# First weight panel of the opening feed-forward loaded, split and consumed in two halves, with new PE warm-up counts

A Trainium2 kernel in raw Bass, reviewed for correctness before it was run.

## The reference

~~~python
import math
import jax, jax.numpy as jnp
from jax import lax
import numpy as np
D_MODEL = 1024
BATCH = 1
SEQ = 512
DEPTH = 1
POOL_WIDTH = D_MODEL // 2
POOL_WINDOWS = (2, 4, 8, 16)
N_POOL_GROUPS = len(POOL_WINDOWS)
POOL_GROUP = POOL_WIDTH // N_POOL_GROUPS
HEAD_DIM = 64
N_HEADS = (D_MODEL // 2) // HEAD_DIM
N_KV = 2
HEADS_PER_KV = N_HEADS // N_KV
Q_WIDTH = N_HEADS * HEAD_DIM
KV_WIDTH = N_KV * HEAD_DIM
CMP_STRIDE = 16
CMP_BLOCK = 2 * CMP_STRIDE
CMP_HIDDEN = 4 * HEAD_DIM
SLC_BLOCK = 64
N_SELECT = 16
WINDOW = 512
Q_BLOCK = SLC_BLOCK
ALIBI_MAX = 8.0
MIX_SIZES = (POOL_WIDTH, Q_WIDTH, KV_WIDTH, KV_WIDTH, KV_WIDTH, KV_WIDTH, KV_WIDTH, KV_WIDTH, 3 * N_HEADS, 2 * D_MODEL)
MIX_IN = sum(MIX_SIZES)
V_SLOTS = (3, 5, 7)
D_FF = 2816
ALPHA = (2.0 * DEPTH) ** 0.25
BETA = (8.0 * DEPTH) ** -0.25
LN_EPS = 1e-5
NEG = -1e30
FORCE = 1e9
kernel_name = 'hybrid_pool_nsa_macaron_block'
def layer_norm(x, g, b):
    xf = x.astype(jnp.float32)
    mu = jnp.mean(xf, axis=-1, keepdims=True)
    var = jnp.mean(jnp.square(xf - mu), axis=-1, keepdims=True)
    return ((xf - mu) * lax.rsqrt(var + LN_EPS) * g + b).astype(x.dtype)
def swiglu(h, w_in, w_out):
    gate, up = jnp.split(h @ w_in, 2, axis=-1)
    return (jax.nn.silu(gate) * up) @ w_out
def masked_softmax(s, mask):
    p = jax.nn.softmax(jnp.where(mask, s, NEG), axis=-1)
    return jnp.where(mask, p, 0.0)
def alibi_slopes(n_heads):
    return (2.0 ** (-ALIBI_MAX * np.arange(1, n_heads + 1) / n_heads)).astype(np.float32)
def cmp_to_slc_overlap(n_cmp, n_slc):
    start = np.arange(n_cmp)[:, None] * CMP_STRIDE
    blk = np.arange(n_slc)[None, :] * SLC_BLOCK
    return ((start < blk + SLC_BLOCK) & (start + CMP_BLOCK > blk)).astype(np.float32)
def pool_mixer(u, pool_w, pool_scale):
    b_, s_, p_ = u.shape
    uf = u.astype(jnp.float32)
    cs = jnp.concatenate([jnp.zeros((b_, 1, p_), jnp.float32), jnp.cumsum(uf, axis=1)], axis=1)
    t = jnp.arange(s_)
    means = []
    for gi, w in enumerate(POOL_WINDOWS):
        csg = cs[:, :, gi * POOL_GROUP:(gi + 1) * POOL_GROUP]
        lo = jnp.maximum(t + 1 - w, 0)
        cnt = (t + 1 - lo).astype(jnp.float32)
        means.append((csg[:, 1:] - csg[:, lo]) / cnt[None, :, None])
    pooled = jnp.stack(means, axis=2)
    delta = (pooled - uf.reshape(b_, s_, N_POOL_GROUPS, POOL_GROUP)).astype(u.dtype)
    mixed = jnp.einsum('bsgc,gcd->bsgd', delta, pool_w)
    return mixed.reshape(b_, s_, p_) * pool_scale
def compress(k, pos, w1, w2):
    b_, g_, s_, d_ = k.shape
    kc = k.reshape(b_, g_, s_ // CMP_STRIDE, CMP_STRIDE, d_)
    blocks = jnp.concatenate([kc[:, :, :-1], kc[:, :, 1:]], axis=3) + pos
    blocks = blocks.reshape(b_, g_, -1, CMP_BLOCK * d_)
    return jax.nn.gelu(blocks @ w1) @ w2
def nsa_attention(q, k_cmp, v_cmp, k_slc, v_slc, k_win, v_win, g_nsa,
                  cmp_pos_k, cmp_k_w1, cmp_k_w2, cmp_pos_v, cmp_v_w1, cmp_v_w2):
    b_, s_, _ = q.shape
    dt = q.dtype
    f32 = jnp.float32
    q = (q * HEAD_DIM ** -0.5).reshape(b_, s_, N_KV, HEADS_PER_KV, HEAD_DIM).transpose(0, 2, 3, 1, 4)
    to_kv = lambda a: a.reshape(b_, s_, N_KV, HEAD_DIM).transpose(0, 2, 1, 3)
    k_cmp, v_cmp, k_slc, v_slc, k_win, v_win = [to_kv(a) for a in (k_cmp, v_cmp, k_slc, v_slc, k_win, v_win)]
    gates = jax.nn.sigmoid(g_nsa).reshape(b_, s_, N_KV, HEADS_PER_KV, 3).transpose(0, 2, 3, 1, 4)
    kc = compress(k_cmp, cmp_pos_k, cmp_k_w1, cmp_k_w2)
    vc = compress(v_cmp, cmp_pos_v, cmp_v_w1, cmp_v_w2)
    n_cmp = kc.shape[2]
    n_slc = s_ // SLC_BLOCK
    n_sel = min(N_SELECT, n_slc)
    ks_blk = k_slc.reshape(b_, N_KV, n_slc, SLC_BLOCK, HEAD_DIM)
    vs_blk = v_slc.reshape(b_, N_KV, n_slc, SLC_BLOCK, HEAD_DIM)
    pad = ((0, 0), (0, 0), (WINDOW, 0), (0, 0))
    kw_pad = jnp.pad(k_win, pad)
    vw_pad = jnp.pad(v_win, pad)
    slopes = jnp.asarray(alibi_slopes(N_HEADS)).reshape(N_KV, HEADS_PER_KV)[None, :, :, None, None]
    cmp_end = jnp.arange(n_cmp) * CMP_STRIDE + CMP_BLOCK - 1
    overlap = jnp.asarray(cmp_to_slc_overlap(n_cmp, n_slc))
    bi = jnp.arange(b_)[:, None, None, None]
    gi = jnp.arange(N_KV)[None, :, None, None]
    blk_ids = jnp.arange(n_slc)
    in_blk = jnp.arange(SLC_BLOCK)
    win_off = jnp.arange(WINDOW + Q_BLOCK) - WINDOW
    m_sel = n_sel * SLC_BLOCK
    def query_block(qb):
        q0 = qb * Q_BLOCK
        t = q0 + jnp.arange(Q_BLOCK)
        qq = lax.dynamic_slice_in_dim(q, q0, Q_BLOCK, axis=3)
        dist = (t[:, None] - cmp_end[None, :]).astype(f32)
        s = jnp.einsum('bghqd,bgnd->bghqn', qq, kc, preferred_element_type=f32)
        p_cmp = masked_softmax(s - slopes * dist, dist >= 0)
        o_cmp = jnp.einsum('bghqn,bgnd->bghqd', p_cmp.astype(dt), vc)
        imp = jnp.einsum('bghqn,nj->bgqj', p_cmp, overlap)
        cur = t // SLC_BLOCK
        forced = (blk_ids[None, :] == 0) | (blk_ids[None, :] == cur[:, None]) | (blk_ids[None, :] == cur[:, None] - 1)
        future = blk_ids[None, :] > cur[:, None]
        score = jnp.where(future, NEG, jnp.where(forced, FORCE, imp))
        _, idx = lax.top_k(score, n_sel)
        k_sel = ks_blk[bi, gi, idx].reshape(b_, N_KV, Q_BLOCK, m_sel, HEAD_DIM)
        v_sel = vs_blk[bi, gi, idx].reshape(b_, N_KV, Q_BLOCK, m_sel, HEAD_DIM)
        pos = (idx[..., None] * SLC_BLOCK + in_blk).reshape(b_, N_KV, Q_BLOCK, m_sel)
        dist = (t[:, None] - pos).astype(f32)[:, :, None]
        s = jnp.einsum('bghqd,bgqmd->bghqm', qq, k_sel, preferred_element_type=f32)
        p = masked_softmax(s - slopes * dist, dist >= 0)
        o_slc = jnp.einsum('bghqm,bgqmd->bghqd', p.astype(dt), v_sel)
        kw = lax.dynamic_slice_in_dim(kw_pad, q0, WINDOW + Q_BLOCK, axis=2)
        vw = lax.dynamic_slice_in_dim(vw_pad, q0, WINDOW + Q_BLOCK, axis=2)
        sp = q0 + win_off
        dist = t[:, None] - sp[None, :]
        valid = (dist >= 0) & (dist < WINDOW) & (sp[None, :] >= 0)
        s = jnp.einsum('bghqd,bgkd->bghqk', qq, kw, preferred_element_type=f32)
        p = masked_softmax(s - slopes * dist.astype(f32), valid)
        o_win = jnp.einsum('bghqk,bgkd->bghqd', p.astype(dt), vw)
        g = lax.dynamic_slice_in_dim(gates, q0, Q_BLOCK, axis=3)
        return g[..., 0:1] * o_cmp + g[..., 1:2] * o_slc + g[..., 2:3] * o_win
    out = lax.map(query_block, jnp.arange(s_ // Q_BLOCK))
    return out.transpose(1, 0, 4, 2, 3, 5).reshape(b_, s_, Q_WIDTH)
def token_mixer(h, w_mix_in, pool_w, pool_scale, cmp_pos_k, cmp_k_w1, cmp_k_w2, cmp_pos_v, cmp_v_w1, cmp_v_w2,
                w_branch_a, w_branch_b, w_mix_out):
    z = h @ w_mix_in
    splits = np.cumsum(MIX_SIZES)[:-1].tolist()
    u_pool, q, k_cmp, v_cmp, k_slc, v_slc, k_win, v_win, g_nsa, g_br = jnp.split(z, splits, axis=-1)
    y_a = pool_mixer(u_pool, pool_w, pool_scale) @ w_branch_a
    y_b = nsa_attention(q, k_cmp, v_cmp, k_slc, v_slc, k_win, v_win, g_nsa,
                        cmp_pos_k, cmp_k_w1, cmp_k_w2, cmp_pos_v, cmp_v_w1, cmp_v_w2) @ w_branch_b
    g_a, g_b = jnp.split(jax.nn.sigmoid(g_br), 2, axis=-1)
    return (g_a * y_a + g_b * y_b) @ w_mix_out
def setup_inputs(seed: int = 0) -> dict:
    key = jax.random.key(seed)
    keys = jax.random.split(key, 40)
    cnt = [0]
    def nrm(shape, scale):
        k = keys[cnt[0]]
        cnt[0] += 1
        return jax.random.normal(k, shape, jnp.float32) * scale
    L, D = DEPTH, D_MODEL
    col_scale = np.concatenate([np.full((n,), BETA if i in V_SLOTS else 1.0) for i, n in enumerate(MIX_SIZES)])
    col_scale = jnp.asarray((col_scale * D ** -0.5).astype(np.float32))
    return {
        'x': nrm((BATCH, SEQ, D), 1.0),
        'c': nrm((BATCH, D), 1.0),
        'ln_in_g': 1.0 + nrm((D,), 0.02),
        'ln_in_b': nrm((D,), 0.02),
        'w_ada': nrm((L, D, 9 * D), D ** -0.5),
        'b_ada': nrm((L, 9 * D), 0.02),
        'ffn1_w_in': nrm((L, D, 2 * D_FF), D ** -0.5),
        'ffn1_w_out': nrm((L, D_FF, D), BETA * D_FF ** -0.5),
        'ln1_g': 1.0 + nrm((L, D), 0.02),
        'ln1_b': nrm((L, D), 0.02),
        'w_mix_in': nrm((L, D, MIX_IN), 1.0) * col_scale,
        'pool_w': nrm((L, N_POOL_GROUPS, POOL_GROUP, POOL_GROUP), POOL_GROUP ** -0.5),
        'pool_scale': 1.0 + nrm((L, POOL_WIDTH), 0.1),
        'cmp_pos_k': nrm((L, CMP_BLOCK, HEAD_DIM), 0.02),
        'cmp_k_w1': nrm((L, CMP_BLOCK * HEAD_DIM, CMP_HIDDEN), (CMP_BLOCK * HEAD_DIM) ** -0.5),
        'cmp_k_w2': nrm((L, CMP_HIDDEN, HEAD_DIM), CMP_HIDDEN ** -0.5),
        'cmp_pos_v': nrm((L, CMP_BLOCK, HEAD_DIM), 0.02),
        'cmp_v_w1': nrm((L, CMP_BLOCK * HEAD_DIM, CMP_HIDDEN), (CMP_BLOCK * HEAD_DIM) ** -0.5),
        'cmp_v_w2': nrm((L, CMP_HIDDEN, HEAD_DIM), CMP_HIDDEN ** -0.5),
        'w_branch_a': nrm((L, POOL_WIDTH, D), BETA * POOL_WIDTH ** -0.5),
        'w_branch_b': nrm((L, Q_WIDTH, D), BETA * Q_WIDTH ** -0.5),
        'w_mix_out': nrm((L, D, D), BETA * D ** -0.5),
        'ln2_g': 1.0 + nrm((L, D), 0.02),
        'ln2_b': nrm((L, D), 0.02),
        'ffn2_w_in': nrm((L, D, 2 * D_FF), D ** -0.5),
        'ffn2_w_out': nrm((L, D_FF, D), BETA * D_FF ** -0.5),
        'ln3_g': 1.0 + nrm((L, D), 0.02),
        'ln3_b': nrm((L, D), 0.02),
    }
def reference(x, c, ln_in_g, ln_in_b, w_ada, b_ada, ffn1_w_in, ffn1_w_out, ln1_g, ln1_b,
              w_mix_in, pool_w, pool_scale, cmp_pos_k, cmp_k_w1, cmp_k_w2, cmp_pos_v, cmp_v_w1, cmp_v_w2,
              w_branch_a, w_branch_b, w_mix_out, ln2_g, ln2_b, ffn2_w_in, ffn2_w_out, ln3_g, ln3_b):
    x = layer_norm(x, ln_in_g, ln_in_b)
    c_act = jax.nn.silu(c)
    for l in range(DEPTH):
        ada = (c_act @ w_ada[l] + b_ada[l]).reshape(c.shape[0], 3, 3, D_MODEL)
        mod = lambda i, j: ada[:, i, j][:, None, :]
        h = x * (1.0 + mod(0, 1)) + mod(0, 0)
        x = layer_norm(ALPHA * x + 0.5 * mod(0, 2) * swiglu(h, ffn1_w_in[l], ffn1_w_out[l]), ln1_g[l], ln1_b[l])
        h = x * (1.0 + mod(1, 1)) + mod(1, 0)
        y = token_mixer(h, w_mix_in[l], pool_w[l], pool_scale[l], cmp_pos_k[l], cmp_k_w1[l], cmp_k_w2[l],
                        cmp_pos_v[l], cmp_v_w1[l], cmp_v_w2[l], w_branch_a[l], w_branch_b[l], w_mix_out[l])
        x = layer_norm(ALPHA * x + mod(1, 2) * y, ln2_g[l], ln2_b[l])
        h = x * (1.0 + mod(2, 1)) + mod(2, 0)
        x = layer_norm(ALPHA * x + 0.5 * mod(2, 2) * swiglu(h, ffn2_w_in[l], ffn2_w_out[l]), ln3_g[l], ln3_b[l])
    return x
_drawn_inputs = setup_inputs
def setup_inputs(seed=0):
    import zlib
    import numpy as np
    out = dict(_drawn_inputs(seed))
    spreads = {}
    factors = {'ln_in_g': 2.737,
     'ln_in_b': 2.95,
     'b_ada': 4.96,
     'ln1_g': 2.98,
     'ln1_b': 2.849,
     'pool_scale': 5.365,
     'cmp_pos_k': 8.0,
     'cmp_k_w1': 8.0,
     'cmp_k_w2': 8.0,
     'cmp_pos_v': 22.978,
     'cmp_v_w1': 2.961,
     'cmp_v_w2': 2.676,
     'ln2_g': 2.809,
     'ln2_b': 2.878,
     'ln3_g': 7.892,
     'ln3_b': 8.716}
    for name, (base, spread) in spreads.items():
        noise = np.random.default_rng([zlib.crc32(name.encode()), seed]).standard_normal(out[name].shape)
        drawn = base * np.exp(spread * noise) if base else spread * noise
        out[name] = __import__('jax').numpy.asarray(drawn.astype(out[name].dtype))
    for name, factor in factors.items():
        out[name] = (out[name] * factor).astype(out[name].dtype)
    return out
~~~

## The kernel before

This version passed the check below.

Parts that the change does not touch are left out, as marked.

~~~python
import math
from contextlib import ExitStack
import numpy as np
import concourse.bass as bass
from concourse import mybir
F32 = mybir.dt.float32
F32R = mybir.dt.float32r
ALU = mybir.AluOpType
ACT = mybir.ActivationFunctionType
AX = mybir.AxisListType
P = 128
D = 1024
T = 512
KT = D // P
TT = T // P
F = 2816
FT = F // P
HEADS, HEAD = 8, 64
GROUPS = 2
HPG = HEADS // GROUPS
STRIDE = 16
N_CMP = T // STRIDE - 1
CPAD = 32
HID_T = 2
PAIRS = 16
WINDOWS = (2, 4, 8, 16)
NEG = -1e30
EPS = 1e-5
ALPHA = 2.0 ** 0.25
GELU_A, GELU_B = math.sqrt(2.0 / math.pi), 0.044715
OUT_SPLIT = (8, 7, 7)
IN_PANELS = 2 * FT
OUT_PANELS = 3 * KT
MIX = ["kc", "vc", "u0", "u1", "u2", "u3", "gate", "q0", "q1", "q2", "q3", "kslc", "kwin",
       "vslc", "poolw", "vwin"]
MIX8 = [n for n in MIX if n != "poolw"]
MIX_BANK = {n: i if i < 8 else i % 2 for i, n in enumerate(MIX8)}
B_FFN1 = 0
B_MIX = B_FFN1 + IN_PANELS + OUT_PANELS
B_BRANCH = B_MIX + len(MIX)
B_MIXOUT = B_BRANCH + 3 * KT
B_FFN2 = B_MIXOUT + KT
N_PANELS = B_FFN2 + IN_PANELS + OUT_PANELS
P_GATE = B_MIX + MIX.index("gate")
assert B_MIX % 4 == 0 and B_FFN2 % 4 == 0
C_BADA, C_LNG, C_LNB, C_PSCALE, C_C = 0, 72, 104, 136, 140
N_COLS = 148
LNS = 4
P_OFF = [0, 128, 384, 768]
P_LEN = 1280
PAIR_UNITS = [(j, br) for j in range(HPG) for br in range(2)]
NPU = len(PAIR_UNITS)
TURNS = [(0, (0, 1)), (1, (0, 1)), (3, (0,)), (3, (1,)), (2, (0,)), (2, (1,))]
TURN_BANK = [4, 5, 7]
PT_T = 3 * P
PT_LEN = 13 * P
O_BANK = 6
FIRST = 6
HALF = T // 2
GROUP = 4
LATE = {1: [7], 2: [5, 6, 7], 3: [7]}
GROUP_BANK = {1: [0, 1, 2, 3], 2: [2, 3, 4, 5]}
SUM_BANK = 6
ROW_BANK = {1: [7, 5], 2: [7, 1], 3: [7]}
LOW_BANK = {1: 4, 2: 0}
SUMS_AT, ROWS_AT = ((4, 1), (4, 2)), (13, 5)
Z0 = {1: 0, 2: 7, 3: 12}
ZH0 = {1: 0, 2: 2, 3: 8}
S0 = {1: 0, 2: 7, 3: 14}
QA0 = {1: 0, 2: 6, 3: 10}
Q0 = {1: 0, 2: 7, 3: 12}
LOW_DVE = [[0, 5], [0]]
LOW_POOL = [[k for k in range(KT) if k not in LOW_DVE[h]] for h in range(2)]
FIRST_LOADS = [("a", 0), ("p", 0), ("a", 1), ("p", 1), ("a", 2), ("a", 3), ("p", 2), ("a", 4), ("a", 5), ("p", 3),
               ("a", 6), ("a", 7), ("p", 4), ("p", 5), ("p", 6)]
FIRST_SPLITS = [[1], [2], [3], [4], [5], [6], [], []]
SPLITS_DVE = 6
AHEAD = 2
WARM, WARM_SUMS, WARM_AGAIN = 6, 2, 4
SQ_ACT = [2, 4, 6]
SQ_DVE = [m for m in range(KT) if m not in SQ_ACT]
LAST_SUMS_AT, LAST_MEAN_AT, LAST_ROWS_AT = 5, 9, 13
LAST_POOL = [4, 5, 6, 7]
LAST_DVE = [m for m in range(KT) if m not in LAST_POOL]
BACK_BANK = [5, 6, 7, 4, 0, 2, 1, 3]
SBUF_BASE = 16512
O_X = SBUF_BASE
O_HHI = O_X + 4 * KT * T
O_HLO = O_HHI + 4 * KT * T
O_RAW = O_HLO + 4 * KT * T
O_WHI = O_RAW + 2 * 4096
O_WLO = O_WHI + 4 * 4096
O_ADARAW = O_WLO + 4 * 4096
O_ACC = O_ADARAW + 3 * 2048
O_SCR = O_ACC + 3 * 4096
O_REGION = O_SCR + 4 * 2048
O_CONST = O_REGION + 2 * FT * 4 * T
MORE_LOADS = {B_MIX: 1, B_MIX + 1: 1, B_MIX + 2: 1, B_MIX + 3: 1,
              B_FFN2: 2, B_FFN2 + 1: 1, B_FFN2 + 2: 2, B_FFN2 + 3: 1, B_FFN2 + 4: 3, B_FFN2 + 5: 3}
def loads_of(p):
    return p // 2 + 1 + sum(n for q, n in MORE_LOADS.items() if q <= p and (p - q) % 2 == 0)
def late_loads(base, odd):
    return base // 2 + 1 + sum(n for q, n in MORE_LOADS.items() if q < base + 6 and (q - odd) % 2 == 0)
def part(h):
    return slice(HALF * h, HALF * h + HALF)
def low_ready(L, h, k):
    if k in LOW_DVE[h]:
        return "dve", len(LOW_DVE[0] + LOW_DVE[1]) * (L - 1) + len(LOW_DVE[0]) * h + LOW_DVE[h].index(k) + 1
    return "pool", len(LOW_POOL[0] + LOW_POOL[1]) * (L - 1) + len(LOW_POOL[0]) * h + LOW_POOL[h].index(k) + 1
def need(eng, sem, value):
    if not isinstance(value, int) or value > 0:
        eng.wait_ge(sem, value)
def build(nc, xT, cols, ada_w, ada1, ffn_in, ffn_out, mix_w, pool_w, branch_w, mixout_w,
          w1, w2, pos, ident_in, dist_in, cbias_in, cmask_in, icnt_in, out):
    with ExitStack() as ctx:
        def at(name, shape, offset, dt=F32):
            return nc.alloc_sbuf_tensor_at(name, shape, dt, offset=offset)
        ctx.enter_context(nc.sbuf_tensor("whole", [P, 53200], F32))
        X = at("X", [P, KT, T], O_X)
        h_hi = at("h_hi", [P, KT, T], O_HHI, F32R)
        h_lo = at("h_lo", [P, KT, T], O_HLO, F32R)
        raw = at("raw", [P, 2, 1024], O_RAW)
# ... lines 123 to 134 left out
        R = O_REGION
# ... lines 136 to 141 left out
        V = at("V", [P, 2, TT, P], R + 12288)
# ... lines 143 to 145 left out
        PT = at("PT", [P, 2, 2, PT_LEN], O_ADARAW)
# ... lines 147 to 155 left out
        G = at("G", [P, TT, 24], R + 55808)
# ... lines 157 to 172 left out
        VC = at("VC", [P, P], o + 1024)
        colv = at("colv", [P, N_COLS], o + 1536)
        ada = at("ada", [P, 72], o + 2144)
        mod = at("mod", [P, 6, 8], o + 2432)
        cact = at("cact", [P, 8], o + 2624)
        posv = at("posv", [P, 2, PAIRS], o + 2688)
        w2s = at("w2s", [P, 2, HID_T, HEAD], o + 2816)
        icnt = at("icnt", [P, 4, 16], o + 3840)
        kcB = at("kcB", [P, 2 * N_CMP], o + 4096)
        st = at("st", [P, 8, TT], o + 4352)
        colp = at("colp", [P, 24], o + 4480)
        inv = at("inv", [P, 4], o + 4576)
        fold = at("fold", [P, P], o + 4608)
        folded = at("folded", [P, 3, 32], o + 5120)
        assert o + 5504 <= 229376
        blocked = at("blocked", [P, 1024], O_SCR + 4096)
        psum = ctx.enter_context(nc.psum_tensor("psum", [P, 8, T], F32))
        def bank(n, w=T):
            return psum[:, n, 0:w]
        def sem(name):
            return ctx.enter_context(nc.semaphore(name))
        raw_landed = [sem(f"raw_landed{i}") for i in range(2)]
        ada_landed = [sem(f"ada_landed{i}") for i in range(3)]
        ada0_landed = [sem(f"ada0_landed{i}") for i in range(KT)]
        x_landed = [sem(f"x_landed{i}") for i in range(4)]
        ident_landed = sem("ident_landed")
        const_landed = sem("const_landed")
        cols_landed = sem("cols_landed")
        mixc_landed = sem("mixc_landed")
        out_stored = sem("out_stored")
        split_hi = sem("split_hi")
        split_done = sem("split_done")
        panels_used = sem("panels_used")
        memset_done = sem("memset_done")
        c_tanh = sem("c_tanh")
        ada_used = sem("ada_used")
        ada_acc_start = sem("ada_acc_start")
        ada_cols = sem("ada_cols")
        ada_taken = sem("ada_taken")
        ada_blocked = sem("ada_blocked")
        ada_folded = sem("ada_folded")
        fold_made = sem("fold_made")
        dve_chain = sem("dve_chain")
        act_chain = sem("act_chain")
        s_added = sem("s_added")
        q_added = sem("q_added")
        sq_done = sem("sq_done")
        x_squared = sem("x_squared")
        x_squared_act = sem("x_squared_act")
        h0_made = sem("h0_made")
        h0_hi = sem("h0_hi")
# ... lines 224 to 321 left out
        ADA_BASE = {1: 0, "mix": 48, 2: 96}
        N_ADA = {1: 6, "mix": 6, 2: 2}
        ADA_CHUNK = {1: 2, "mix": 5, 2: 8}
        ADA_SLOT = {1: [0, 0, 0], "mix": [16, 16, 16], 2: [32, 32, 32]}
# ... lines 326 to 333 left out
        def _(sp):
            def panel(p, src, width=1024, slot=None):
                need(sp, split_done, p - 1)
                sp.dma_start(raw[:, slot, 0:width], src).then_inc(raw_landed[slot], 16)
            def ada_unit(phase, step, q):
                u = ADA_BASE[phase] + N_ADA[phase] * step + q
                need(sp, ada_used, u - (2 if N_ADA[phase] == 6 else 1))
                col = (ADA_CHUNK[phase] + q // 2) * 1024 + (q % 2) * 512
                sp.dma_start(ada_raw[:, q % 3, :], ada_w[step, :, col:col + 512]).then_inc(
                    ada_landed[q % 3], 16)
            def feed_forward(n):
# ... lines 345 to 355 left out
                if n == 2:
                    for p in range(GROUP):
                        need(sp, split_done, base + p - 1)
                        for i in range(2):
                            q, left = 6 * (2 * p + i), GROUP
                            while left:
                                w = min(left, 8 - q % 8)
                                to = (GROUP * (i + 1) - left) * P
                                sp.dma_start(raw[:, p % 2, to:to + w * P],
                                             ffn_in[n - 1, q // 16, q // 8 % 2, :, q % 8 * P:(q % 8 + w) * P]).then_inc(
                                    raw_landed[p % 2], 16)
                                q, left = q + w, left - w
                    for p in range(GROUP, 6):
                        need(sp, split_done, base + p - 1)
                        for i in range(4):
                            q = 6 * (4 * (p - GROUP) + i) + GROUP
                            sp.dma_start(raw[:, p % 2, 2 * i * P:(2 * i + 2) * P],
                                         ffn_in[n - 1, q // 16, q // 8 % 2, :, q % 8 * P:(q % 8 + 2) * P]).then_inc(
                                raw_landed[p % 2], 16)
                for p in range(7 if n == 1 else 6, 8):
                    panel(base + p, ffn_in[n - 1, p // 2, p % 2, :, :], slot=p % 2)
                if n == 2:
                    sp.wait_ge(h_low_dve, low_ready(2, 1, 0)[1])
                    sp.wait_ge(h_low_pool, low_ready(2, 1, 7)[1])
                step(0, True, False)
                with sp.Fori(1, KT) as it:
                    step(it, True)
                with sp.Fori(KT, FT // 2 - 1) as it:
                    step(it, False)
                ob = base + IN_PANELS
                with sp.Fori(0, 2) as it:
                    for m4 in range(4):
                        off = 0
                        for j, kn in enumerate(OUT_SPLIT):
                            i = 3 * m4 + j
                            panel(ob + 12 * it + i,
                                  ffn_out[n - 1, 4 * it + m4, :, off * P:(off + kn) * P],
                                  width=kn * P, slot=i % 2)
                            off += kn
            for i in range(4):
                sp.dma_start(X[:, 2 * i:2 * i + 2, :], xT[:, 2 * i:2 * i + 2, :]).then_inc(
                    x_landed[i], 16)
            sp.dma_start(colv[:, :], cols[:, :]).then_inc(cols_landed, 16)
            sp.dma_start(ident[:, :], ident_in[:, :]).then_inc(ident_landed, 16)
            for kind, i in FIRST_LOADS:
                if kind == "p":
                    panel(i, ffn_in[0, i // 2, i % 2, :, :], slot=i % 2)
                else:
                    sp.dma_start(ada_first[i][:, :, :], ada1[i, :, :, :]).then_inc(ada0_landed[i], 16)
            sp.dma_start(posv[:, :, :], pos[:, :, :]).then_inc(const_landed, 16)
            sp.dma_start(w2s[:, :, :, :], w2[:, :, :, :]).then_inc(const_landed, 16)
            sp.dma_start(icnt[:, :, :], icnt_in[:, :, :]).then_inc(const_landed, 16)
            feed_forward(1)
            k8 = 0
            for i, name in enumerate(MIX):
                p = B_MIX + i
                if name == "poolw":
                    panel(p, pool_w[:, :], width=512, slot=p % 2)
                elif i < GROUP:
                    need(sp, split_done, p - 1)
                    for k in range(2 * i, 2 * i + 2):
                        at_ = GROUP * (k % 2) * P
                        sp.dma_start(raw[:, p % 2, at_:at_ + GROUP * P].rearrange("p (m c) -> p m c", c=P),
                                     mix_w[0:GROUP, :, k * P:(k + 1) * P].rearrange("m p c -> p m c")).then_inc(
                            raw_landed[p % 2], 16)
                    k8 += 1
                else:
                    panel(p, mix_w[k8, :, :], slot=p % 2)
                    k8 += 1
            def branch_panel(i):
# ... lines 426 to 429 left out
            for i in range(5):
                branch_panel(i)
            sp.wait_ge(o_made, NPU - 1)
            for i in range(3 * KT):
                if i >= 3:
# ... lines 435 to 441 left out
            for i, m in enumerate(range(KT)):
                sp.wait_ge(first_half_out, i + 1)
                sp.dma_start(out[m, :, part(0)], X[:, m, part(0)]).then_inc(out_stored, 16)
            for i in range(KT // 2):
                sp.wait_ge(last_act, i + 1)
                sp.wait_ge(last_dve, i + 1)
                sp.dma_start(out[2 * i:2 * i + 2, :, part(1)].rearrange("m p t -> p m t"),
                             X[:, 2 * i:2 * i + 2, part(1)]).then_inc(out_stored, 16)
            sp.wait_ge(out_stored, 16 * (KT + KT // 2))
        @block.gpsimd
        def _(gp):
            gp.memset(ones[:, :], 1.0).then_inc(memset_done, 1)
            gp.memset(cpad[:, :, :], 0.0).then_inc(memset_done, 1)
            gp.memset(inv[:, 0:2], 0.5 / D)
            gp.memset(inv[:, 2:4], 1.0 / D).then_inc(memset_done, 1)
            def split(p, slot):
                gp.wait_ge(split_hi, p + 1)
                gp.tensor_tensor(w_lo[:, slot, :], raw[:, slot % 2, :], w_hi[:, slot, :].bitcast(F32),
                                 ALU.subtract).then_inc(split_done, 1)
            def splits(start, end):
                head, tail = -(-start // 4), end // 4
# ... lines 463 to 473 left out
            def whole_h():
                gp.wait_ge(h_low_dve, low_ready(1, 1, 0)[1])
                gp.tensor_tensor(hh[:, 0, :], h_hi[:, 0, :].bitcast(F32), h_lo[:, 0, :].bitcast(F32), ALU.add)
                gp.wait_ge(split_hi, P_GATE + 1)
                gp.tensor_tensor(hh[:, 5, part(0)], h_hi[:, 5, part(0)].bitcast(F32), h_lo[:, 5, part(0)].bitcast(F32),
                                 ALU.add).then_inc(split_done, 1)
            def alibi(j, heads=(0, 1)):
                if j >= 2:
                    gp.wait_ge(shifted, 16 * (j - 1))
                if j == 1:
                    gp.wait_ge(v_turned, 2)
                for hd in heads:
                    gp.tensor_scalar(abias[j % 2][:, hd, :], dist[:, :], 2.0 ** -(HPG * hd + j + 1), None,
                                     ALU.mult).then_inc(bias_made, 1)
            def normalize(u):
                for t in range(TT - 1):
                    gp.wait_ge(scales_made, 3 * u + 1 + t // 2)
                    for hd in range(2):
                        n = 8 * u + 2 * t + hd
                        pr = Pr[:, u % 2, hd, P_OFF[t]:P_OFF[t] + P * (t + 1)]
                        gp.tensor_scalar(pr, pr, pscl[:, n:n + 1], None, ALU.mult).then_inc(probs_pool, 1)
            def low(L, h, m):
                gp.wait_ge(h_hi_done, 8 + 16 * (L - 1) + 8 * h + m + 1)
                gp.tensor_tensor(h_lo[:, m, part(h)], hh[:, m, part(h)], h_hi[:, m, part(h)].bitcast(F32),
                                 ALU.subtract).then_inc(h_low_pool, 1)
            for L, end in ((1, B_MIX), (2, B_FFN2)):
                if L == 1:
                    split(0, 0)
                    gp.wait_ge(split_done, 1 + SPLITS_DVE)
                    splits(1 + SPLITS_DVE, end + 3)
                if L == 2:
                    splits(start, P_GATE)
                    whole_h()
                    splits(P_GATE + 1, B_MIX + MIX.index("kwin") + 1)
                    gp.wait_ge(mixc_landed, 16 * 5)
                    alibi(0)
                    splits(B_MIX + MIX.index("kwin") + 1, B_BRANCH)
                    normalize(0)
                    alibi(1)
                    splits(B_BRANCH, B_BRANCH + 2)
                    for u in range(1, NPU):
                        normalize(u)
                        if u < 5:
                            alibi((u + 3) // 2, ((u + 1) % 2,))
                        elif u < 7:
                            split(B_BRANCH + u - 3, (B_BRANCH + u - 3) % 4)
                    splits(B_BRANCH + 4, end + 3)
                for m in (1, 2, 3, 4):
                    low(L, 0, m)
                split(end + 3, 3)
                for m in (6, 7):
                    low(L, 0, m)
# ... lines 526 to 528 left out
            splits(start, N_PANELS)
            gp.wait_ge(rows_copied, 3)
            for m in LAST_POOL:
                gp.tensor_tensor(X[:, m, part(0)], X[:, m, part(0)], scr[:, 3, 0:HALF],
                                 ALU.subtract).then_inc(pool_centred, 1)
            gp.wait_ge(rows_copied, 4)
            for i, m in enumerate(LAST_POOL):
                gp.wait_ge(pool_centred, i + 1)
                gp.tensor_tensor(X[:, m, part(0)], X[:, m, part(0)], scr[:, 3, HALF:], ALU.mult).then_inc(pool_xhat, 1)
        @block.tensor
        def _(pe):
# ... lines 540 to 544 left out
            def panel_over_h(p, wslot, b, h_wait=None):
                pe.wait_ge(split_done, p + 1)
                for k in range(KT):
                    if h_wait is not None:
# ... lines 549 to 667 left out
            def group(L):
                p0 = (B_MIX, B_FFN2)[L - 1]
                for h in range(2):
                    for k in range(KT):
# ... lines 672 to 676 left out
                        if h == 0 and k % 2 == 0:
                            pe.wait_ge(split_done, p0 + k // 2 + 1)
                        for m in range(GROUP):
                            ins = product(psum[:, GROUP_BANK[L][m], part(h)], k // 2, GROUP * (k % 2) + m,
                                          h_hi[:, k, part(h)], h_lo[:, k, part(h)], k == 0, k == KT - 1)
                        if h == 1 and k % 2 == 1:
                            ins.then_inc(panels_used, 1)
                        if h == 0:
                            beside(L, 1, k)
            def feed_forward(n):
                base, cb = in_base(n), chunk_base(n)
                def chunk(it, c2, b, taken=None):
                    c = 2 * it + c2
                    need(pe, hidden_made, cb + c - 1 if taken is None else taken)
                    for gu in range(2):
                        panel_over_h(base + 2 * c + gu, 2 * c2 + gu, b + gu)
                if n == 1:
                    for i in range(FIRST * KT):
                        k, m = divmod(i, FIRST)
                        if m == (0 if k else 1) and k + 1 < KT:
                            first_modulation_cols(k + 1)
                        if m == (0 if k else 3) and k + AHEAD < KT:
                            first_modulation_rows(k + AHEAD)
                        if m == 0:
                            pe.wait_ge(h_split, k + 1)
                        if i in (2, 3):
                            pe.wait_ge(rows_copied, i - 1)
                        if i % 8 == 0:
                            pe.wait_ge(split_done, base + i // 8 + 1)
                        ins = product(bank(m), (i // 8) % 4, i % 8, h_hi[:, k, :], h_lo[:, k, :], k == 0, k == KT - 1)
                        if i % 8 == 7:
                            ins.then_inc(panels_used, 1)
                    chunk(1, 1, 6, 0)
                    chunk(2, 0, 0, cb + 1)
                    chunk(2, 1, 2, cb + 2)
                else:
                    group(2)
                    pe.wait_ge(xhat_done, 40)
                    for k in range(KT):
                        if k % 4 == 0:
                            pe.wait_ge(split_done, base + GROUP + k // 4 + 1)
                        for gu in range(2):
                            ins = product(bank(gu), k // 4, 2 * (k % 4) + gu, h_hi[:, k, :], h_lo[:, k, :],
                                          k == 0, k == KT - 1)
                        if k % 4 == 3:
                            ins.then_inc(panels_used, 1)
                    chunk(1, 1, 6, 0)
                    chunk(2, 0, 0, cb + 3)
                    chunk(2, 1, 2, cb + 2)
                with pe.Fori(3, FT // 2) as it:
                    chunk(it, 0, 0)
                    chunk(it, 1, 2)
                ob = base + IN_PANELS
                zb = Z0[1 if n == 1 else 3]
                def out_tiles(it):
                    if it == 0:
                        sum_modulation(6, N_ADA[n] // 2, 3 if n == 1 else 7)
                    for m4 in range(3 if it == 1 else 4):
# ... lines 735 to 738 left out
                        for j, kn in enumerate(OUT_SPLIT):
                            i = 3 * m4 + j
                            pe.wait_ge(split_done, ob + 12 * it + i + 1)
                            if it == 0 and m4 == 0:
                                pe.wait_ge(act_split, cb + k + kn)
# ... lines 744 to 751 left out
                for h in range(2):
                    pe.wait_ge(z_done, zb + 6 + h)
                    k = 0
                    for j, kn in enumerate(OUT_SPLIT):
                        if h == 0:
                            pe.wait_ge(split_done, ob + 21 + j + 1)
                        for kk in range(kn):
                            ins = product(psum[:, 5 - h, part(h)], 1 + j, kk, act_hi[:, k, part(h)],
# ... lines 760 to 800 left out
            def gate_columns():
                pe.wait_ge(split_done, P_GATE + 1)
                for k in range(KT):
                    q = 32 * (k % 4)
# ... lines 805 to 886 left out
            p = pidx["poolw"]
            pe.wait_ge(split_done, p + 1)
            pe.wait_ge(pool_split, 4)
            for g in range(4):
# ... lines 891 to 972 left out
            for m in range(KT):
# ... lines 974 to 983 left out
                if m == 0:
                    weigh(NPU - 1)
                pe.wait_ge(split_done, p + 1)
                for k in range(4):
                    product(bank(b + 2), p % 4, k, pool_hi[:, k, :], pool_lo[:, k, :], k == 0, k == 3)
# ... lines 989 to 995 left out
            for m in range(LATE[2][0]):
                p = B_MIXOUT + m
                if m >= 2:
                    pe.wait_ge(z_done, Z0[2] + m - 1)
                pe.wait_ge(split_done, p + 1)
                for k in range(KT):
                    if m == 0:
# ... lines 1003 to 1007 left out
            for h in range(2):
                for i, m in enumerate(LATE[2]):
# ... lines 1010 to 1014 left out
                    if h == 0:
                        pe.wait_ge(split_done, p + 1)
                    for k in range(KT):
                        ins = product(psum[:, (m + h) % 2, part(h)], p % 4, k, mixed_hi[:, k, part(h)],
# ... lines 1019 to 1025 left out
        def _(act):
            chain = [0]
            def link(ins):
                chain[0] += 1
                ins.then_inc(act_chain, 1)
                act.wait_ge(act_chain, chain[0])
            def split(p, slot, filled):
                act.wait_ge(raw_landed[slot % 2], 16 * filled)
                need(act, panels_used, p - 3)
                if isinstance(p, int) and p == P_GATE:
                    act.activation(gate_w[:, :].rearrange("p (k c) -> p k c", c=32),
                                   raw[:, slot % 2, :].rearrange("p (k c) -> p k c", c=P)[:, :, 0:32],
                                   ACT.Copy).then_inc(split_hi, 1)
                    return
                act.activation(w_hi[:, slot, :], raw[:, slot % 2, :], ACT.Copy).then_inc(split_hi, 1)
            todo = [0]
            def split_before(used):
                while todo[0] < min(used + 3, N_PANELS):
                    p = todo[0]
                    split(p, p % 4, loads_of(p))
                    todo[0] += 1
            def wait_used(used):
                split_before(used)
                act.wait_ge(panels_used, used)
            def square(L, m):
                act.wait_ge(z_done, Z0[L] + m + 1)
                if m >= 2:
                    act.wait_ge(q_added, QA0[L] + max(m - 2, 1))
                act.activation(scr[:, 2 + m % 2, :], X[:, m, :], ACT.Square).then_inc(sq_done, 1)
            def first_row(k):
                act.wait_ge(first_rows, k + 1)
                act.activation(arow[:, k, :], psum[:, 6 + k % 2, 0:2 * P],
                               ACT.Copy).then_inc(first_rows_taken, 1)
            def norm():
                act.wait_ge(var_done, 1)
                act.activation(psum[:, 4, HALF + 24:HALF + 28], psum[:, 4, HALF + 20:HALF + 24],
                               ACT.Sqrt).then_inc(std_done, 1)
                first_row(0)
                split(0, 0, 1)
                def make_h(m):
                    act.wait_ge(xhat_done, m)
                    act.wait_ge(first_mod, m + 1)
                    act.activation(hbuf[:, m, :], X[:, m, :], ACT.Identity,
                                   bias=mod[:, 1, m:m + 1], scale=mod[:, 0, m:m + 1]).then_inc(h_made, 1)
                def make_hi(m):
                    act.wait_ge(h_made, m)
                    act.activation(h_hi[:, m, :], hbuf[:, m, :], ACT.Copy).then_inc(h_hi_done, 1)
                act.wait_ge(scaled, 1)
                act.activation(scr[:, 2, :], bank(2), ACT.Copy).then_inc(rows_copied, 1)
                act.wait_ge(first_mod, 1)
                for h in range(2):
                    act.wait_ge(h0_made, h + 1)
                    act.activation(h_hi[:, 0, part(h)], psum[:, 4 + h, part(h)], ACT.Identity,
                                   bias=mod[:, 1, 0:1]).then_inc(h_hi_done if h else h0_hi, 1)
                act.activation(scr[:, 3, :], bank(3), ACT.Copy).then_inc(rows_copied, 1)
                first_row(1)
                todo[0] = 1
                for m in range(KT):
                    for p in FIRST_SPLITS[m]:
                        split(p, p % 4, loads_of(p))
                        todo[0] += 1
                    if m + 1 < KT:
                        make_h(m + 1)
                        make_hi(m + 1)
                    if m + AHEAD < KT:
                        first_row(m + AHEAD)
                act.wait_ge(mod_ready, 1)
                for m in range(KT):
                    scale_x(0, m)
            def scale_x(L, m):
                act.wait_ge(xhat_done, (8, 24, 40)[L])
                act.activation(X[:, m, :], X[:, m, :], ACT.Identity,
                               bias=mod[:, 3, m:m + 1], scale=mod[:, 2, m:m + 1]).then_inc(x_scaled, 1)
            def square_half(L, i, h):
# ... lines 1100 to 1106 left out
            def norm_halves(L):
# ... lines 1108 to 1117 left out
                def make(h, m):
# ... lines 1119 to 1122 left out
                    act.wait_ge(h_made, 7 + 14 * (L - 1) + 7 * h + m)
                    act.activation(h_hi[:, m, part(h)], to, ACT.Copy).then_inc(h_hi_done, 1)
                for i in range(late):
                    square_half(L, i, 0)
# ... lines 1127 to 1145 left out
                if L == 1:
                    act.wait_ge(panels_used, B_MIX)
                    act.dma_start(w1k[:, :, :], w1[0, :, :, :]).then_inc(mixc_landed, 16)
                    act.dma_start(w1v[:, :, :], w1[1, :, :, :]).then_inc(mixc_landed, 16)
# ... lines 1150 to 1162 left out
            def last_norm():
# ... lines 1164 to 1174 left out
                for i in range(2):
                    act.wait_ge(rows_ready, 2 * 3 + 1 + i)
                    act.activation(scr[:, 3, part(i)], psum[:, (5, 7)[i], part(i)], ACT.Copy).then_inc(rows_copied, 1)
                act.wait_ge(mod_ready, 4)
                for m in range(5):
# ... lines 1180 to 1198 left out
            def feed_forward(n):
                base, cb = in_base(n), chunk_base(n)
                def chunk(it, c2, b=None):
                    c = 2 * it + c2
                    if not (isinstance(c, int) and c == 0):
                        act.wait_ge(hidden_made, cb + c)
                        act.activation(act_hi[:, c - 1, :] if isinstance(c, int) else
                                       act_hi[:, bass.ds(c - 1, 1), :].rearrange("p o t -> p (o t)"),
                                       scr[:, 1 - c2, :], ACT.Copy).then_inc(act_hi_done, 1)
                    if b is None:
                        split(base + 2 * c + 3, (2 * c2 + 3) % 4, late_loads(base, 1) + c + 1)
# ... lines 1210 to 1240 left out
                act.wait_ge(hidden_made, cb + FT)
                act.activation(act_hi[:, FT - 1, :], scr[:, (FT - 1) % 2, :], ACT.Copy).then_inc(act_hi_done, 1)
            act.preload_act_table(ACT.Tanh)
            for m in SQ_ACT:
# ... lines 1245 to 1259 left out
            def take_u(g):
                act.activation(pads[:, g % 2, 16:528], bank(2 + g), ACT.Copy).then_inc(act_evac, 1)
            def pool_high(g):
                act.wait_ge(pool_delta, g + 2)
                act.activation(pool_hi[:, g, :], pads[:, 2 + g % 2, 16:528], ACT.Copy).then_inc(pool_hi_done, 1)
            def take_q(j):
                wait_used(taken(f"q{j}"))
                act.activation(qT[:, j, :], bank(MIX_BANK[f"q{j}"]), ACT.Copy, scale=HEAD ** -0.5).then_inc(act_evac, 1)
            wait_used(B_MIX + GROUP)
            act.wait_ge(pool_delta, 1)
            take_u(0)
# ... lines 1271 to 1275 left out
            wait_used(taken("gate"))
            act.activation(vT[:, 0, :], bank(MIX_BANK["gate"]), ACT.Copy).then_inc(act_evac, 1)
            act.wait_ge(pool_delta, 3)
            take_u(3)
# ... lines 1280 to 1292 left out
            def take_k(br, name):
                wait_used(taken(name))
                act.activation(kT[:, br, :], bank(MIX_BANK[name]), ACT.Copy).then_inc(act_evac, 1)
            act.wait_ge(gates_summed, 1)
            act.activation(G[:, :, :], G[:, :, :], ACT.Tanh, scale=0.5).then_inc(gates_tanh, 1)
# ... lines 1298 to 1310 left out
            def take_turned(u, i):
# ... lines 1312 to 1317 left out
                src = bank(TURN_BANK[i % 3], w * len(heads)).rearrange("p (h c) -> p h c", c=w)
                act.activation(dst, src, ACT.Copy).then_inc(turned_act, 1)
            def take_heads(j):
                act.wait_ge(o_made, 2 * j + 2)
                act.activation(o_hi[:, j, :], bank(O_BANK), ACT.Copy).then_inc(o_hi_done, 1)
            for t in range(TT):
                exps(0, t)
            def take_v(v, name):
                act.wait_ge(panels_used, taken(name))
                act.activation(vT[:, v, :], bank(MIX_BANK[name]), ACT.Copy).then_inc(act_evac, 1)
            split_before(taken("vslc"))
            take_v(0, "vslc")
# ... lines 1330 to 1335 left out
            for g in range(GROUPS):
                if g == 0:
                    act.wait_ge(v_turned, 1)
                    act.activation(V[:, 0, :, :].rearrange("p t c -> p (t c)"), bank(2), ACT.Copy).then_inc(v_taken, 1)
                act.wait_ge(cmp_PT, g + 1)
                act.activation(PcT[:, g, :], bank(4 + g), ACT.Copy).then_inc(cmp_PT_taken, 1)
            for s in range(1, NPU + 1):
                if s < NPU:
# ... lines 1344 to 1359 left out
            for m in range(KT):
# ... lines 1361 to 1368 left out
                act.wait_ge(br_mixed, m + 1)
                act.activation(mixed_hi[:, m, :], tab[:, m % 2, 0, :], ACT.Copy).then_inc(br_hi, 1)
            act.preload_act_table(ACT.Sqrt)
            for m in range(LATE[2][0]):
# ... lines 1373 to 1384 left out
        def _(dve):
# ... lines 1386 to 1460 left out
            def late_tile(L, i, h):
# ... lines 1462 to 1465 left out
                else:
                    dve.wait_ge(panels_used, (0, B_MIX, B_FFN2, N_PANELS)[L] - len(late) + i + 1)
                if h == 0 and i == 0:
                    dve.wait_ge(s_added, S0[L] + (7 if L < 3 else 6))
# ... lines 1470 to 1518 left out
            def normalize(L, h, m):
                n = 8 + 16 * (L - 1) + 8 * h + m + 1
                b = ROW_BANK[L][h]
                dve.wait_ge(rows_ready, 2 * L + h + 1)
                dve.tensor_tensor(X[:, m, part(h)], X[:, m, part(h)], psum[:, b, 0:HALF], ALU.subtract).then_inc(scaled, 1)
                dve.wait_ge(scaled, n)
                dve.tensor_tensor(X[:, m, part(h)], X[:, m, part(h)], psum[:, b, HALF:], ALU.mult).then_inc(xhat_done, 1)
# ... lines 1526 to 1530 left out
            def low(L, h, k):
                dve.wait_ge(h_hi_done, 8 + 16 * (L - 1) + 8 * h + k + 1)
                src = psum[:, SUM_BANK if k == 0 and h == 0 else LOW_BANK[L], 0:HALF]
                dve.tensor_tensor(h_lo[:, k, part(h)], src, h_hi[:, k, part(h)].bitcast(F32),
                                  ALU.subtract).then_inc(h_low_dve, 1)
            def norm_halves(L):
                last = len(LATE[L]) - 1
# ... lines 1538 to 1582 left out
            def last_norm():
# ... lines 1584 to 1589 left out
                for m in LAST_DVE:
                    dve.tensor_tensor(X[:, m, part(0)], X[:, m, part(0)], psum[:, 5, part(0)],
                                      ALU.subtract).then_inc(scaled, 1)
                dve.wait_ge(rows_copied, 4)
                for i, m in enumerate(LAST_DVE):
# ... lines 1595 to 1996 left out
def _tiles(w):
    K, N = w.shape
# ... lines 1999 to 2028 left out
def kernel(**inputs):
# ... lines 2030 to 2063 left out
    for name in arrays:
        arrays[name] = np.ascontiguousarray(arrays[name])
        ins[name] = nc.dram_tensor(f"in_{name}", arrays[name].shape, F32, kind="ExternalInput").ap()
    out = nc.dram_tensor("out_0", (KT, P, T), F32, kind="ExternalOutput").ap()
# ... lines 2068 to 2073 left out
~~~

## The change

The first matmuls of the opening feed-forward wait for a whole 1024-column weight panel to land and be split into high and low parts. The change loads panel 0 as two 512-column DMAs and splits each half separately on ScalarE and GpSimd. PE's wait on the panel's split before its first four products is then for the first half alone (`first_lo`), and its wait for the whole panel's split comes only at the fifth. The load bookkeeping counts the extra DMA through `MORE_LOADS`, and the warm-up matmul counts are retuned for the earlier start.

~~~diff
--- before.py
+++ after.py
@@ -70,14 +70,14 @@
 QA0 = {1: 0, 2: 6, 3: 10}
 Q0 = {1: 0, 2: 7, 3: 12}
 LOW_DVE = [[0, 5], [0]]
 LOW_POOL = [[k for k in range(KT) if k not in LOW_DVE[h]] for h in range(2)]
-FIRST_LOADS = [("a", 0), ("p", 0), ("a", 1), ("p", 1), ("a", 2), ("a", 3), ("p", 2), ("a", 4), ("a", 5), ("p", 3),
+FIRST_LOADS = [("a", 0), ("half", 0), ("a", 1), ("half", 1), ("p", 1), ("a", 2), ("a", 3), ("p", 2), ("a", 4), ("a", 5), ("p", 3),
                ("a", 6), ("a", 7), ("p", 4), ("p", 5), ("p", 6)]
 FIRST_SPLITS = [[1], [2], [3], [4], [5], [6], [], []]
 SPLITS_DVE = 6
 AHEAD = 2
-WARM, WARM_SUMS, WARM_AGAIN = 6, 2, 4
+WARM, WARM_SUMS, WARM_AGAIN = 9, 1, 2
 SQ_ACT = [2, 4, 6]
 SQ_DVE = [m for m in range(KT) if m not in SQ_ACT]
 LAST_SUMS_AT, LAST_MEAN_AT, LAST_ROWS_AT = 5, 9, 13
 LAST_POOL = [4, 5, 6, 7]
@@ -94,9 +94,9 @@
 O_ACC = O_ADARAW + 3 * 2048
 O_SCR = O_ACC + 3 * 4096
 O_REGION = O_SCR + 4 * 2048
 O_CONST = O_REGION + 2 * FT * 4 * T
-MORE_LOADS = {B_MIX: 1, B_MIX + 1: 1, B_MIX + 2: 1, B_MIX + 3: 1,
+MORE_LOADS = {0: 1, B_MIX: 1, B_MIX + 1: 1, B_MIX + 2: 1, B_MIX + 3: 1,
               B_FFN2: 2, B_FFN2 + 1: 1, B_FFN2 + 2: 2, B_FFN2 + 3: 1, B_FFN2 + 4: 3, B_FFN2 + 5: 3}
 def loads_of(p):
     return p // 2 + 1 + sum(n for q, n in MORE_LOADS.items() if q <= p and (p - q) % 2 == 0)
 def late_loads(base, odd):
@@ -195,8 +195,10 @@
         ada_landed = [sem(f"ada_landed{i}") for i in range(3)]
         ada0_landed = [sem(f"ada0_landed{i}") for i in range(KT)]
         x_landed = [sem(f"x_landed{i}") for i in range(4)]
         ident_landed = sem("ident_landed")
+        first_hi = sem("first_hi")
+        first_lo = sem("first_lo")
         const_landed = sem("const_landed")
         cols_landed = sem("cols_landed")
         mixc_landed = sem("mixc_landed")
         out_stored = sem("out_stored")
@@ -397,9 +399,12 @@
                     x_landed[i], 16)
             sp.dma_start(colv[:, :], cols[:, :]).then_inc(cols_landed, 16)
             sp.dma_start(ident[:, :], ident_in[:, :]).then_inc(ident_landed, 16)
             for kind, i in FIRST_LOADS:
-                if kind == "p":
+                if kind == "half":
+                    cols_ = slice(512 * i, 512 * i + 512)
+                    sp.dma_start(raw[:, 0, cols_], ffn_in[0, 0, 0, :, cols_]).then_inc(raw_landed[0], 16)
+                elif kind == "p":
                     panel(i, ffn_in[0, i // 2, i % 2, :, :], slot=i % 2)
                 else:
                     sp.dma_start(ada_first[i][:, :, :], ada1[i, :, :, :]).then_inc(ada0_landed[i], 16)
             sp.dma_start(posv[:, :, :], pos[:, :, :]).then_inc(const_landed, 16)
@@ -497,9 +502,13 @@
                 gp.tensor_tensor(h_lo[:, m, part(h)], hh[:, m, part(h)], h_hi[:, m, part(h)].bitcast(F32),
                                  ALU.subtract).then_inc(h_low_pool, 1)
             for L, end in ((1, B_MIX), (2, B_FFN2)):
                 if L == 1:
-                    split(0, 0)
+                    for h in range(2):
+                        gp.wait_ge(split_hi if h else first_hi, 1)
+                        cols_ = slice(512 * h, 512 * h + 512)
+                        gp.tensor_tensor(w_lo[:, 0, cols_], raw[:, 0, cols_], w_hi[:, 0, cols_].bitcast(F32),
+                                         ALU.subtract).then_inc(split_done if h else first_lo, 1)
                     gp.wait_ge(split_done, 1 + SPLITS_DVE)
                     splits(1 + SPLITS_DVE, end + 3)
                 if L == 2:
                     splits(start, P_GATE)
@@ -700,9 +709,11 @@
                         if m == 0:
                             pe.wait_ge(h_split, k + 1)
                         if i in (2, 3):
                             pe.wait_ge(rows_copied, i - 1)
-                        if i % 8 == 0:
+                        if i == 0:
+                            pe.wait_ge(first_lo, 1)
+                        elif i == 4 or i % 8 == 0:
                             pe.wait_ge(split_done, base + i // 8 + 1)
                         ins = product(bank(m), (i // 8) % 4, i % 8, h_hi[:, k, :], h_lo[:, k, :], k == 0, k == KT - 1)
                         if i % 8 == 7:
                             ins.then_inc(panels_used, 1)
@@ -1060,9 +1071,13 @@
                 act.wait_ge(var_done, 1)
                 act.activation(psum[:, 4, HALF + 24:HALF + 28], psum[:, 4, HALF + 20:HALF + 24],
                                ACT.Sqrt).then_inc(std_done, 1)
                 first_row(0)
-                split(0, 0, 1)
+                def first_split(h):
+                    act.wait_ge(raw_landed[0], 16 * (h + 1))
+                    cols_ = slice(512 * h, 512 * h + 512)
+                    act.activation(w_hi[:, 0, cols_], raw[:, 0, cols_], ACT.Copy).then_inc(split_hi if h else first_hi, 1)
+                first_split(0)
                 def make_h(m):
                     act.wait_ge(xhat_done, m)
                     act.wait_ge(first_mod, m + 1)
                     act.activation(hbuf[:, m, :], X[:, m, :], ACT.Identity,
@@ -1071,8 +1086,9 @@
                     act.wait_ge(h_made, m)
                     act.activation(h_hi[:, m, :], hbuf[:, m, :], ACT.Copy).then_inc(h_hi_done, 1)
                 act.wait_ge(scaled, 1)
                 act.activation(scr[:, 2, :], bank(2), ACT.Copy).then_inc(rows_copied, 1)
+                first_split(1)
                 act.wait_ge(first_mod, 1)
                 for h in range(2):
                     act.wait_ge(h0_made, h + 1)
                     act.activation(h_hi[:, 0, part(h)], psum[:, 4 + h, part(h)], ACT.Identity,
~~~

## The check

The check is the build for the chip, then a run in the instruction-level simulator with its race detector on. The run must end, and the outputs must be finite and agree with the reference within bounds. The ways it can end:

A. it passes
B. a data race: two accesses to the same memory (SBUF, PSUM or DRAM) that nothing orders, a PSUM bank conflict among them
C. a semaphore race: a wait that different increments can meet, or an increment or clear that is not ordered with a wait and can change what the wait sees
D. deadlock or hang: instructions wait on each other for ever, whether the build finds the cycle, the simulator stops, or the run times out
E. NaN or inf turns up in an output or on the way
F. wrong values: finite, but they differ from the reference by more than the check allows
G. a read of memory that was never written or still holds another tile's data, or an access out of bounds
H. the build refuses the kernel: no space, an operand or instruction that the hardware rules do not allow, or a check of the builder such as low-precision accumulation
I. the chip stops the program with an error

## The review, before the run

**`raw_landed[0]`: who raises it and who waits.** SP issues `("half", 0)`, `("a", 1)` and `("half", 1)` with no wait between them. The "half" branch calls `sp.dma_start` directly and has no `need(sp, ...)`. Both halves end in `.then_inc(raw_landed[0], 16)`, so two DMAs are in flight on one semaphore.

ScalarE's `first_split(0)` waits `raw_landed[0] >= 16 * (0 + 1)`, which is 16 of a possible 32. Sixteen can come from half 0, from half 1, or from a mix of engine completions of both. Nothing in the code makes half 0 finish first. The Trainium skill's "DMA: Bandwidth & Descriptors" says that completion is not FIFO per issuing engine. It also says that two in-flight DMAs sharing a semaphore can satisfy a partial wait before the earlier data has landed. The copy `w_hi[:, 0, 0:512] <- raw[:, 0, 0:512]` is therefore not ordered after the DMA that writes those bytes.

The old code avoids this shape wherever it is visible:
- `panel(p)` waits `split_done >= p - 1`, so each slot has one load in flight.
- `x_landed` and `ada0_landed` have one semaphore per DMA.
- Panels made of several DMAs (`B_MIX`, `B_FFN2`) are awaited only at their full count through `MORE_LOADS`.

This is the first visible partial wait on a landing semaphore with two loads outstanding. `first_split(1)` waits 32, the full count, and is sound.

**Later load counts.** `MORE_LOADS[0] = 1` adds one for every even panel.
- `loads_of(2)` = 2 + 1 = 3, so the wait is 48: half 0, half 1 and panel 2.
- `loads_of(4)` = 4, and `loads_of(1)` = 1 is unchanged.
- `late_loads(0, 0)` becomes 2, since 0 < 6 and the parity matches. `late_loads(0, 1)` stays 1.
- Later bases inherit the same +1 on the even slot. Safe, provided the omitted output-panel waits use these helpers, as FFN2 already requires.

**`split_hi` and `split_done`.** Only the second half raises each, so both still count one for panel 0. The first half uses the new `first_hi` and `first_lo`, each raised once and awaited at 1. GpSimd's half 0 waits `first_hi >= 1`, and its half 1 waits `split_hi >= 1`. The DVE splits of panels 1 to 6 see the same totals as before.

**PE.** Products i = 0 to 3 read columns 0 to 511 after `first_lo >= 1`. The wait at `i == 4` is `split_done >= 1`, which covers columns 512 to 1023. At i = 8 the wait is 2, as before. `panels_used` still rises at i = 7. Safe.

**Reuse of raw slot 0.** Panel 2 is loaded after `split_done >= 1`. That follows both GpSimd halves in engine order, and through `first_hi` and `split_hi` both ScalarE reads. Panel 4 rewrites `w_hi` slot 0 only after `panels_used >= 1`. Safe.

**Deadlock.** SP reaches half 1 and panel 1 with no wait, and panel 2 is the first to need `split_done`. `first_split(1)` sits after `scaled >= 1` and depends only on a DMA. PE's waits at i = 2 and 3 on `rows_copied` do not feed back into it. No cycle appears in the lines shown.

**Shapes and numerics.** Source and destination are both [128, 512] slices, the arithmetic per element is unchanged, and the two halves cover all 1024 columns. `w_hi` remains float32r, and GpSimd reads it through the same bitcast.

**Warm-up.** 9, 1 and 2 replace 6, 2 and 4. The loops themselves are omitted. A bank index taken from the trip number would be a risk, but a plain repeat count is likelier.

**Least trust:** `act.wait_ge(raw_landed[0], 16 * (h + 1))` at h = 0. A semaphore for each half would close it. If the simulator completes one queue's DMAs strictly in order and its detector accepts that, the version passes. The per-DMA semaphores elsewhere argue against that.

Chances: A 16%, B 9%, C 68%, D 2%, E 0.5%, F 2%, G 1.5%, H 0.5%, I 0.5%.

Forecast: C.

## The result

The version failed with a semaphore race.

~~~text
SemaphoreRace: Activation (I-5694) waits for semaphore $100 raw_landed0 >= 16, which can be met by SP (I-133) (incremented it to 16) and also by SP (I-135) (incremented it to 32): on hardware the wait may pass after either.
~~~

## The repair

A later version passed the same check. Against the failing version:

~~~diff
--- before.py
+++ after.py
@@ -89,19 +89,19 @@
 O_HLO = O_HHI + 4 * KT * T
 O_RAW = O_HLO + 4 * KT * T
 O_WHI = O_RAW + 2 * 4096
 O_WLO = O_WHI + 4 * 4096
 O_ADARAW = O_WLO + 4 * 4096
 O_ACC = O_ADARAW + 3 * 2048
 O_SCR = O_ACC + 3 * 4096
 O_REGION = O_SCR + 4 * 2048
 O_CONST = O_REGION + 2 * FT * 4 * T
-MORE_LOADS = {0: 1, B_MIX: 1, B_MIX + 1: 1, B_MIX + 2: 1, B_MIX + 3: 1,
+MORE_LOADS = {B_MIX: 1, B_MIX + 1: 1, B_MIX + 2: 1, B_MIX + 3: 1,
               B_FFN2: 2, B_FFN2 + 1: 1, B_FFN2 + 2: 2, B_FFN2 + 3: 1, B_FFN2 + 4: 3, B_FFN2 + 5: 3}
 def loads_of(p):
     return p // 2 + 1 + sum(n for q, n in MORE_LOADS.items() if q <= p and (p - q) % 2 == 0)
 def late_loads(base, odd):
     return base // 2 + 1 + sum(n for q, n in MORE_LOADS.items() if q < base + 6 and (q - odd) % 2 == 0)
 def part(h):
     return slice(HALF * h, HALF * h + HALF)
 def low_ready(L, h, k):
     if k in LOW_DVE[h]:
@@ -190,18 +190,19 @@
         def bank(n, w=T):
             return psum[:, n, 0:w]
         def sem(name):
             return ctx.enter_context(nc.semaphore(name))
         raw_landed = [sem(f"raw_landed{i}") for i in range(2)]
         ada_landed = [sem(f"ada_landed{i}") for i in range(3)]
         ada0_landed = [sem(f"ada0_landed{i}") for i in range(KT)]
         x_landed = [sem(f"x_landed{i}") for i in range(4)]
         ident_landed = sem("ident_landed")
+        half_landed = sem("half_landed")
         first_hi = sem("first_hi")
         first_lo = sem("first_lo")
         const_landed = sem("const_landed")
         cols_landed = sem("cols_landed")
         mixc_landed = sem("mixc_landed")
         out_stored = sem("out_stored")
         split_hi = sem("split_hi")
         split_done = sem("split_done")
         panels_used = sem("panels_used")
@@ -396,19 +397,19 @@
                             off += kn
             for i in range(4):
                 sp.dma_start(X[:, 2 * i:2 * i + 2, :], xT[:, 2 * i:2 * i + 2, :]).then_inc(
                     x_landed[i], 16)
             sp.dma_start(colv[:, :], cols[:, :]).then_inc(cols_landed, 16)
             sp.dma_start(ident[:, :], ident_in[:, :]).then_inc(ident_landed, 16)
             for kind, i in FIRST_LOADS:
                 if kind == "half":
                     cols_ = slice(512 * i, 512 * i + 512)
-                    sp.dma_start(raw[:, 0, cols_], ffn_in[0, 0, 0, :, cols_]).then_inc(raw_landed[0], 16)
+                    sp.dma_start(raw[:, 0, cols_], ffn_in[0, 0, 0, :, cols_]).then_inc(raw_landed[0] if i else half_landed, 16)
                 elif kind == "p":
                     panel(i, ffn_in[0, i // 2, i % 2, :, :], slot=i % 2)
                 else:
                     sp.dma_start(ada_first[i][:, :, :], ada1[i, :, :, :]).then_inc(ada0_landed[i], 16)
             sp.dma_start(posv[:, :, :], pos[:, :, :]).then_inc(const_landed, 16)
             sp.dma_start(w2s[:, :, :, :], w2[:, :, :, :]).then_inc(const_landed, 16)
             sp.dma_start(icnt[:, :, :], icnt_in[:, :, :]).then_inc(const_landed, 16)
             feed_forward(1)
             k8 = 0
@@ -1067,19 +1068,19 @@
                 act.wait_ge(first_rows, k + 1)
                 act.activation(arow[:, k, :], psum[:, 6 + k % 2, 0:2 * P],
                                ACT.Copy).then_inc(first_rows_taken, 1)
             def norm():
                 act.wait_ge(var_done, 1)
                 act.activation(psum[:, 4, HALF + 24:HALF + 28], psum[:, 4, HALF + 20:HALF + 24],
                                ACT.Sqrt).then_inc(std_done, 1)
                 first_row(0)
                 def first_split(h):
-                    act.wait_ge(raw_landed[0], 16 * (h + 1))
+                    act.wait_ge(raw_landed[0] if h else half_landed, 16)
                     cols_ = slice(512 * h, 512 * h + 512)
                     act.activation(w_hi[:, 0, cols_], raw[:, 0, cols_], ACT.Copy).then_inc(split_hi if h else first_hi, 1)
                 first_split(0)
                 def make_h(m):
                     act.wait_ge(xhat_done, m)
                     act.wait_ge(first_mod, m + 1)
                     act.activation(hbuf[:, m, :], X[:, m, :], ACT.Identity,
                                    bias=mod[:, 1, m:m + 1], scale=mod[:, 0, m:m + 1]).then_inc(h_made, 1)
                 def make_hi(m):
~~~

## Which parts matter

Each of these was run through the same check:

- only the part of the repair at lines 98 to 98 (from `MORE_LOADS = {0: 1, B_MIX: 1, B_MIX + 1: 1, B_MIX + 2: 1, B_MIX + 3: 1`) of the failing version: failed with a semaphore race, as before
- only the part of the repair at lines 199 to 199 (from `first_hi = sem("first_hi")`) of the failing version: failed with a semaphore race, as before
- the repair without its part at lines 98 to 98 (from `MORE_LOADS = {0: 1, B_MIX: 1, B_MIX + 1: 1, B_MIX + 2: 1, B_MIX + 3: 1`) of the failing version: deadlocked ("DeadlockException: Deadlock detected! / simulate(): machine quiescent with 11 timeline(s) still parked — deadlock: /   core 0 I-1379: parked on DeviceAcquire { device: Engine { engine: PE, component: WAIT_STAGE }, role: OTHER, parts: DeviceParts { mask: 65535, mode: 0 } }")
- the repair without its part at lines 405 to 405 (from `sp.dma_start(raw[:, 0, cols_], ffn_in[0, 0, 0, :, cols_]).then_inc(raw`) of the failing version: deadlocked ("DeadlockException: Deadlock detected! / simulate(): machine quiescent with 21 timeline(s) still parked — deadlock: /   core 0 I-1310: parked on SemWait { wait: SyncWait { sync_type: semaphore, id: 183, ant_name: Some("h_split"), wait_mode: sem_ge_imm, wait_value: Some(1), wait_reg: None }, receive_overhead_ns: 12 }")
- the repair without its part at lines 1076 to 1076 (from `act.wait_ge(raw_landed[0], 16 * (h + 1))`) of the failing version: deadlocked ("DeadlockException: Deadlock detected! / simulate(): machine quiescent with 18 timeline(s) still parked — deadlock: /   core 0 I-1310: parked on SemWait { wait: SyncWait { sync_type: semaphore, id: 183, ant_name: Some("h_split"), wait_mode: sem_ge_imm, wait_value: Some(1), wait_reg: None }, receive_overhead_ns: 12 }")

## Why

**The fault.** Three pieces of the change meet on one semaphore.

- `FIRST_LOADS` holds `("a", 0), ("half", 0), ("a", 1), ("half", 1)`.
- The "half" branch on SP is `sp.dma_start(raw[:, 0, cols_], ffn_in[0, 0, 0, :, cols_]).then_inc(raw_landed[0], 16)`, with no wait in front of it.
- ScalarE's `first_split(0)` runs `act.wait_ge(raw_landed[0], 16 * (h + 1))` with h = 0, so it waits for 16.

SP issues half 0, the load of `ada_first[1]` and half 1 back to back. Half 0 and half 1 can therefore both be in flight with a total of 32 increments on `raw_landed[0]`, while ScalarE waits for 16.

The tool says exactly this. The wait `raw_landed0 >= 16` "can be met by SP (I-133) (incremented it to 16) and also by SP (I-135) (incremented it to 32)". The first two increments of that semaphore in SP's order are half 0 and half 1. The gap of two between the numbers fits the one DMA that stands between them.

No later load joins the ambiguity. Panel 2 is the next load into slot 0, and it waits for `split_done` to reach 1, which follows both halves' splits. `first_split(1)` waits for 32, the full count of both halves, and is not named.

**The repair.** Half 0 now raises `half_landed`, and half 1 alone raises `raw_landed[0]` for panel 0. `first_split` waits for 16 on the matching semaphore. When either wait runs, only one DMA can have raised its semaphore, because panel 2 still waits for `split_done`. The wait now names the half that it reads, so this is a cure and not a way to quiet the checker.

The repair has four parts, and the runs show how they hang together.

- **Declaring `half_landed` alone, or dropping the `0: 1` entry alone:** the semaphore race stays.
- **Without the changed DMA line (405):** nothing raises `half_landed`. ScalarE stops at `first_split(0)`, ahead of the `h_hi` writes for tile 0, and PE is parked on `h_split` >= 1.
- **Without the changed wait (1076):** `first_split(0)` is met by half 1, and `first_split(1)` then wants 32 on `raw_landed[0]`. Half 1 gave only 16. The next 16 come from panel 2, which SP issues only after `split_done` reaches 1. GpSimd raises that only after `split_hi`, which `first_split(1)` itself raises. That is a cycle.
- **Without dropping `0: 1` (98):** `loads_of(2)` stays 3, so the split of panel 2 waits for 48. Half 1 and panel 2 give 32. The third load, panel 4, stands later in SP's order behind `split_done` >= 3, which needs panel 2 split. ScalarE and SP wait on each other. The tool lists a parked PE instruction, which is consistent with this but is not itself the cycle.

The `0: 1` entry did not cause the race. It was correct for two loads on `raw_landed[0]` and became wrong once half 0 moved away.

**What has nothing to do with it.** `first_hi`, `first_lo`, the halved GpSimd subtraction, PE's waits at `i == 0` and `i == 4`, and the warm-up counts 9, 1 and 2 all remain in the version that passed.

**Not settled.** No run shows whether the failing version's numbers were right in the simulator. Leaving out only the declaration was not run, nor was another possible cure, waiting for 32 before the first half's split.

## On a chip

Yes, it can do harm on a chip: the skill page "DMA: Bandwidth & Descriptors" states that completion is not FIFO per issuing engine, and that two in-flight DMAs on one semaphore let a partial wait pass on the later one's early engine completions, with stale data observed on trn2. Here ScalarE could then copy bytes of `raw[:, 0, 0:512]` into `w_hi` before half 0 has landed. How often this would happen, and how far the output would move, is not run.

## The review in hindsight

The review forecast C and named the right line. The deciding step was to add up the increments that could be outstanding when the wait runs: "ScalarE's `first_split(0)` waits `raw_landed[0] >= 16 * (0 + 1)`, which is 16 of a possible 32." It had first checked that the "half" branch has no `need(sp, ...)`. It then compared the pattern with the rest of the visible code, where the landing semaphores it listed have one load in flight or are awaited at their full count.

One gap lies in the remedy: "A semaphore for each half would close it." That answers the race at the line it names but is not a whole repair. Moving half 0 off `raw_landed[0]` also changes the count that `loads_of` assumes. The review had just worked out `loads_of(2)` = 3 from "half 0, half 1 and panel 2", so it had the number that shows the `0: 1` entry must then go. The run that kept this entry deadlocked.

## What to carry to other kernels

When one load is cut into several DMAs, check for every wait on the landing semaphore that its value is the total of all increments that can have been issued on that semaphore by that moment, those already landed included, unless the DMAs left out are issued only after a wait that shows the counted ones landed. A smaller value need not say which piece has landed. Give each piece that is awaited separately its own semaphore. Then recount every later wait on the old semaphore, since a count left too high by one load turned the race here into a deadlock.
